# A change to a kernel

A Trainium2 kernel in Tile for eight cores. Each change is traced through the code before it is run; then its result is given, and at the end why.

## The inputs

From the reference program:

~~~python
D_MODEL = 2048
BATCH = 1
SEQ = 256
DEPTH = 2
PLE_DIM = 256
D_FF = 4 * D_MODEL
N_EVEN = (DEPTH + 1) // 2
N_ODD = DEPTH // 2
NORM_EPS = 1e-6
POOL_WINDOWS = (2, 4, 8, 16)
POOL_GROUP = D_MODEL // 16
POOL_WIDTH = POOL_GROUP * len(POOL_WINDOWS)
GLA_HEADS = 4
GLA_WIDTH = D_MODEL - POOL_WIDTH
GLA_DV = GLA_WIDTH // GLA_HEADS
GLA_DK = GLA_DV // 2
GLA_QK = GLA_HEADS * GLA_DK
GLA_GATE_RANK = 16
GLA_TAU = 16.0
GLA_CHUNK = 64
EVEN_SPLITS = (POOL_WIDTH, POOL_WIDTH + GLA_QK, POOL_WIDTH + 2 * GLA_QK,
               POOL_WIDTH + 2 * GLA_QK + GLA_WIDTH, POOL_WIDTH + 2 * GLA_QK + 2 * GLA_WIDTH)
EVEN_IN = POOL_WIDTH + 2 * GLA_QK + 2 * GLA_WIDTH + GLA_GATE_RANK
EVEN_MIX = POOL_WIDTH + GLA_WIDTH
RWKV_HEAD = 64
RWKV_WIDTH = D_MODEL // 2
RWKV_HEADS = RWKV_WIDTH // RWKV_HEAD
RWKV_DECAY_RANK = 64
RWKV_A_RANK = 64
RWKV_GATE_RANK = 160
RWKV_IN = 3 * RWKV_WIDTH + RWKV_DECAY_RANK + RWKV_A_RANK + RWKV_GATE_RANK
RWKV_LN_EPS = 64e-5
DIL_HEAD = 128
~~~

The reference program's inputs, by name, type and shape, before any split over the cores:

~~~text
x: bfloat16 [1, 256, 2048]
p: bfloat16 [2, 1, 256, 256]
norm_mix_pre: bfloat16 [2, 2048]
norm_mix_post: bfloat16 [2, 2048]
norm_ffn_pre: bfloat16 [2, 2048]
norm_ffn_post: bfloat16 [2, 2048]
ev_w_in: bfloat16 [1, 2048, 5136]
ev_w_out: bfloat16 [1, 2048, 2048]
pool_w: bfloat16 [1, 4, 128, 128]
pool_scale: bfloat16 [1, 512]
gla_gate_w2: bfloat16 [1, 16, 768]
gla_gate_b: bfloat16 [1, 768]
gla_norm: bfloat16 [1, 384]
od_w_in: bfloat16 [1, 2048, 6432]
od_w_out: bfloat16 [1, 2048, 2048]
rwkv_mu: bfloat16 [1, 3360]
rwkv_w0: bfloat16 [1, 1024]
rwkv_w2: bfloat16 [1, 64, 1024]
rwkv_a0: bfloat16 [1, 1024]
rwkv_a2: bfloat16 [1, 64, 1024]
rwkv_g2: bfloat16 [1, 160, 1024]
rwkv_k_k: bfloat16 [1, 1024]
rwkv_k_a: bfloat16 [1, 1024]
rwkv_r_k: bfloat16 [1, 16, 64]
rwkv_ln_w: bfloat16 [1, 1024]
rwkv_ln_b: bfloat16 [1, 1024]
ffn_up: bfloat16 [2, 2048, 8192]
ffn_down: bfloat16 [2, 8192, 2048]
ple_proj: bfloat16 [2, 256, 2048]
ple_gate: bfloat16 [2, 2048, 2048]
ple_norm: bfloat16 [2, 2048]
~~~

## The kernel

This version passes the check below. Parts that the changes do not touch are left out, as marked.

~~~python
import contextlib
import numpy as np
from concourse import mybir, bass
A8 = ("core_a", "core_b", "hbm")
BF = mybir.dt.bfloat16
F32 = mybir.dt.float32
ALU = mybir.AluOpType
ACT = mybir.ActivationFunctionType
AX = mybir.AxisListType
GROUPS = [list(range(8))]
D = 2048
EPS = 1e-6
def input_shard_spec():
    return {
        "norm_mix_post": (None, A8),
        "norm_ffn_pre": (None, A8),
        "norm_ffn_post": (None, A8),
        "ple_norm": (None, A8),
        "ev_w_out": (None, None, A8),
        "od_w_out": (None, None, A8),
        "ffn_up": (None, None, A8),
        "ffn_down": (None, A8, None),
# ... lines 23 to 69 left out
    mult = (
        ((qi - kj) <= 128).astype(np.float64)
        + ((qi - kj) % 4 == 0)
        + ((qi - kj) % 16 == 0)
    ) * (kj <= qi)
# ... lines 75 to 78 left out
def kernel(tc, ins, outs):
# ... lines 80 to 94 left out
    ):
        cnt = [0]
        phase = [None]
        GLOBAL = set("xT R Rx Rb st allst tot rs_v XG0 XG1 xg0 xg1 sq ysb ptmp nv pv e4 gg projh xgp ygg pa pb0 pb1 pc pb_in".split())
        phases = contextlib.ExitStack()
        def enter(name):
            phases.close()
            phase[0] = phases.enter_context(tc.sbuf_pool(name=name, bufs=1))
        enter("mixer0")
        scopes = contextlib.ExitStack()
        def T(shape, dt=BF, tag=None, bufs=1, pool=None):
            cnt[0] += 1
            pool = pool or (sb if tag in GLOBAL else phase[0])
            return pool.tile(shape, dt, name=f"t{cnt[0]}_{tag or 'x'}", tag=tag or f"t{cnt[0]}", bufs=bufs)
        def ACC():
            cnt[0] += 1
            return pacc.tile([128, 512], F32, name=f"acc{cnt[0]}", tag="acc")
        def PS(dt=F32):
            cnt[0] += 1
            return pst.tile([128, 512 if dt == F32 else 1024], dt, name=f"ps{cnt[0]}", tag="ps")
        def mm(o, l, r, start=True, stop=True):
            return nc.tensor.matmul(o, l, r, start=start, stop=stop, skip_group_check=True)
        fill_bank = pfill.tile([128, 512], F32, name="fill_bank", tag="fill")
        def fill(n):
            for _ in range(n):
                mm(fill_bank[:], ones[:], ones[:, 0:1].to_broadcast([128, 512]))
        xga = [sb.tile([128, 8, 256], BF, name=f"xga{j}", tag=f"xga{j}") for j in range(2)]
        xgb = [sb.tile([128, 8, 256], BF, name=f"xgb{j}", tag=f"xgb{j}") for j in range(2)]
        ul = sb.tile([128, 8, 256], BF, name="ul", tag="ul")
        NST = 10
        stbuf = [sb.tile([128, 8, 2], F32, name=f"stb{i}", tag=f"stb{i}") for i in range(NST)]
        NSEM = NST + 2 * 14 + 2
# ... lines 127 to 129 left out
        def landing():
            turn[0] ^= 1
            return xga if turn[0] else xgb
        def bcast(dst, src, pattern, kind="repeat"):
            recv = cc.sems[nsem[0]]
            nsem[0] += 1
            inc = cc.remote_dma_broadcast_einops(dst, src, remote_sem=recv, **{kind: pattern})
            cc.wait_inc(recv, inc, acquire=[dst])
        flight = []
        gate_on = [None, 0]
        def gate_loads(inst, depth=3):
            gate_on[0], gate_on[1] = inst.ins.name, depth
        pv = nc.vector.partition_id()
        def load(dst, src, depth=3):
# ... lines 144 to 150 left out
            for name in after:
                tc.add_manual_dep(
# ... lines 153 to 158 left out
        def small(dst, src):
            nc.sync.dma_start(out=dst, in_=src)
        mats = cp.tile([128, 7 * 128], BF, name="mats")
# ... lines 162 to 170 left out
        identf = cp.tile([128, 128], F32, name="identf")
        xown = T([128, 2, 256], tag="xown")
        ones = cp.tile([128, 128], BF, name="ones")
        nc.vector.memset(ones[:], 1.0)
        cmat = cp.tile([128, 128], BF, name="cmat")
        onesf = cp.tile([128, 256], F32, name="onesf")
        nc.vector.memset(onesf[:], 1.0)
        neghalf = cp.tile([128, 4], F32, name="neghalf")
# ... lines 179 to 186 left out
        def wtile(name, width, tag=None):
            return wp.tile([128, 16, width], BF, name=name, tag=tag or name)
        def two(v):
            return v.rearrange("(t p) -> t p", p=128)
        def one(v):
            return v.rearrange("(t p) -> t p", t=1)
# ... lines 193 to 220 left out
        def prow(names, src, width=128):
            r = nrow[0]
            for i, nm in enumerate(names):
                rows[nm] = r + i
            small(pb_in[r : r + len(names), 0:width], src)
            nrow[0] += len(names)
# ... lines 227 to 231 left out
        wo_p = wp.tile([128, 4, 256], BF, name="wo_p", tag="wo_p")
        load(wo_p[:], ins["ev_w_out"][0][0:512].rearrange("(t p) f -> p t f", p=128))
        wo_g = wp.tile([96, 16, 256], BF, name="wo_g", tag="wo")
        load(wo_g[:], ins["ev_w_out"][0][512:2048].rearrange("(t p) f -> p t f", p=96))
        ups, downs = {}, {}
        def load_ups(l, which=range(4)):
            us = ins["ffn_up"][l].rearrange("(r j p) f -> p j r f", j=2, p=128)
            ups.setdefault(l, [])
            for j in range(2):
                for h in range(2):
                    if j * 2 + h not in which:
                        continue
                    t = wp.tile([128, 4, 1024], BF, name=f"up{l}{j}{h}", tag="ffn", bufs=7)
                    for q in range(2):
                        load(t[:, 2 * q : 2 * q + 2, :], us[:, j, h * 4 + 2 * q : h * 4 + 2 * q + 2, :])
                    ups[l].append(t)
        def load_downs(l, qs):
            ds_ = ins["ffn_down"][l].rearrange("(t p) f -> p t f", p=128)
            for q in qs:
                t = wp.tile([128, 2, 2048], BF, name=f"dn{l}{q}", tag="ffn", bufs=7)
                for e in range(2):
                    load(t[:, e, :], ds_[:, q * 2 + e, :])
                downs.setdefault(l, []).append(t)
        def load_ple(l):
            pj = wp.tile([128, 2, 256], BF, name=f"pj{l}", tag="pj", bufs=1)
            load(pj[:], ins["ple_proj"][l].rearrange("(t p) f -> p t f", p=128))
            pn = wp.tile([128, 2, 256], BF, name=f"pn{l}", tag="pn", bufs=1)
            load(pn[:], ins["p"][l][0].rearrange("(t p) f -> p t f", p=128))
            g = wp.tile([128, 16, 256], BF, name=f"pg{l}", tag="pg", bufs=1)
            for q in range(2):
                load(g[:, 8 * q : 8 * q + 8, :], ins["ple_gate"][l].rearrange("(t p) f -> p t f", p=128)[:, 8 * q : 8 * q + 8, :])
            return g, pj, pn
# ... lines 264 to 296 left out
        def nat_stats(parts, ncol=2):
            ps = PS()
            for t in range(2):
                for i, s in enumerate(parts):
                    P = s.shape[0]
                    mm(ps[:, t : t + 1], s[:, t * 128 : (t + 1) * 128], ones[0:P, 0:1], i == 0, i == len(parts) - 1)
            return ps
        last_st = [None]
        def gather_stats(parts):
            ps = nat_stats(parts)
            st = T([128, 2], F32, tag="st", bufs=2)
            last_st[0] = nc.vector.tensor_copy(st[:], ps[:, 0:2])
            allst = stbuf[nst[0]]
            nst[0] += 1
            bcast(allst[:], st[:], "R p f -> S p R f")
            return allst
        def total(allst):
            tot = T([128, 2], F32, tag="tot", bufs=2)
            nc.vector.tensor_reduce(tot[:], allst[:].rearrange("p r t -> p t r"), AX.X, ALU.add)
            return tot
        def rsqrt(dst, src, mul, eps, n=2):
            v = T([128, 4], F32, tag="rs_v", bufs=2)
            nc.vector.tensor_scalar(v[:, 0:n], src, mul, eps, ALU.mult, ALU.add)
            nc.gpsimd.tensor_tensor(dst, v[:, 0:n], neghalf[:, 0:n], ALU.pow)
        def row_bcast(r, P=128):
            ps = PS()
            for t in range(2):
                mm(ps[0:P, t * 128 : (t + 1) * 128], r[:, t : t + 1].to_broadcast([128, P]), identf[:])
            return ps
# ... lines 326 to 334 left out
        R = T([128, 2], F32, tag="R", bufs=2)
        rsqrt(R[:], ss0[:], 1.0 / D, EPS)
        XG = landing()
# ... lines 338 to 353 left out
        def own_x():
            tp = PS(BF)
            for j in range(2):
                for t in range(2):
                    nc.tensor.transpose(
                        tp[:, j * 256 + t * 128 : j * 256 + (t + 1) * 128], xown[:, t, j * 128 : (j + 1) * 128], ident
                    )
            xT = T([128, 2, 256], F32, tag="xT", bufs=2)
            nc.vector.tensor_copy(xT[:].rearrange("p j t -> p (j t)"), tp[:, 0:512])
            return xT
# ... lines 364 to 368 left out
        def load_params(l):
            n = 18 if l == 0 else nrow[0]
            pps = PS(BF)
            nc.tensor.transpose(pps[:, 0:n], pb_in[0:n, :], ident[0:n, 0:n])
            pbs[l] = T([128, 64], F32, tag=f"pb{l}")
            nc.vector.tensor_copy(pbs[l][:, 0:n], pps[:, 0:n])
        def P(name, i=0, n=128):
            if name in crows:
                return pc[0:n, crows[name] + i : crows[name] + i + 1]
            r = rows[name] + i
            return (pbs[1] or pbs[0])[0:n, r : r + 1]
        def P2(name):
            r = rows[name]
            return (pbs[1] or pbs[0])[:, r : r + 2]
        fill(4)
        rps = row_bcast(R)
        Rb = T([128, 256], F32, tag="Rb", bufs=2)
        nc.vector.tensor_copy(Rb[:], rps[:, 0:256])
        ORDER = [(j, r) for j in range(2) for r in range(8)]
        def projT(ps, w, c0, m, XG):
            for i, (j, r) in enumerate(ORDER):
                mm(ps, w[:, 2 * r + j, c0 : c0 + m], XG[j][:, r, :], i == 0, i == 15)
        def projN(ps, w, c0, n, XG, t):
            for i, (j, r) in enumerate(ORDER):
                mm(ps, XG[j][:, r, t * 128 : (t + 1) * 128], w[:, 2 * r + j, c0 : c0 + n], i == 0, i == 15)
        def norm_of(allst):
            v = T([128, 2], F32, tag="nv", bufs=2)
            nc.vector.tensor_scalar(v[:], total(allst)[:], 1.0 / D, EPS, ALU.mult, ALU.add)
            return v
        def prescale(xT, gnext):
            xgp = T([128, 2, 256], F32, tag="xgp")
            for j in range(2):
                nc.gpsimd.tensor_scalar(xgp[:, j, :], xT[:, j, :], P(gnext, j), None, ALU.mult)
            return xgp
        def send_xg(make):
            XG = landing()
            for j in range(2):
                xg = T([128, 256], tag=f"xg{j}", bufs=2)
                make(j, xg[:])
                bcast(XG[j][:], xg[:], "R p f -> S p R f")
            return XG
        def x_stats(xn_):
            sq = T([128, 2, 256], tag="sq", bufs=2)
            for j in range(2):
                nc.scalar.activation(sq[:, j, :], xn_[:, j, :], ACT.Square)
            return lambda: gather_stats([sq[:, 0, :], sq[:, 1, :]])
        def post_pre(yps, gpost, gnext, xT, e4=None):
            with tc.manual_schedule(engines={mybir.EngineType.Activation, mybir.EngineType.DVE}):
                return post_pre_(yps, gpost, gnext, xT, e4)
        def post_pre_(yps, gpost, gnext, xT, e4):
# ... lines 419 to 437 left out
            R = T([128, 2], F32, tag="R", bufs=2)
# ... lines 439 to 442 left out
            def make(j, dst):
                tmp = T([128, 256], F32, tag="ptmp", bufs=2)
                nc.vector.tensor_tensor(tmp[:], rb[:, 0:256], ygg[:, j, :], ALU.mult)
                nc.vector.tensor_tensor(dst, tmp[:], xgp[:, j, :], ALU.add)
            XG = send_xg(make)
# ... lines 448 to 453 left out
        def ffn_ple(l, xT, XG, xst, last):
            enter(f"ffn{l}")
            accs = [ACC() for _ in range(4)]
            H = T([128, 8, 256], tag="H")
# ... lines 458 to 486 left out
            for j in range(2):
                snd = T([128, 8, 256], tag="snd", bufs=2)
                for dp in range(4):
                    if j == 1 and dp == 3:
                        red = mm(fill_bank[:, 0:256], ident, recvs[0][:, 0, :])
                        XA = landing()
                        for jj in range(2):
                            xa = T([128, 256], tag=f"xg{jj}", bufs=2)
                            i_ = nc.vector.tensor_scalar(xa[:], xT[:, jj, :], P(f"ple_norm{l}", jj), None, ALU.mult)
                            tc.add_manual_dep(
# ... lines 497 to 567 left out
            def gate_mm(ps, X, j, m):
                for r in range(8):
                    mm(
                        ps[:, m * 256 : (m + 1) * 256],
                        pg[:, 2 * r + j, m * 128 : (m + 1) * 128],
                        X[j][:, r, :],
                        j == 0 and r == 0 and m == 0,
                        j == 1 and r == 7,
                    )
# ... lines 577 to 581 left out
            R = T([128, 2], F32, tag="R", bufs=2)
            nc.gpsimd.tensor_tensor(R[:], v[:], neghalf[:, 0:2], ALU.pow)
            YG = landing()
# ... lines 585 to 617 left out
            def gate(m):
                z = T([128, 256], F32, tag="zz", bufs=2)
                nc.vector.tensor_tensor(z[:], gpb[:, m * 256 : (m + 1) * 256], rr[:], ALU.mult)
                nc.vector.tensor_tensor(z[:], z[:], ta[:, m, :], ALU.add)
                nc.scalar.activation(th[:, m, :], z[:], ACT.Tanh, scale=0.5)
            def update(m):
                gp = T([128, 256], F32, tag="gp", bufs=2)
                nc.vector.scalar_tensor_tensor(gp[:], th[:, m, :], 1.0, projh[:, m, :], ALU.add, ALU.mult)
                nc.vector.tensor_tensor(xn_[:, m, :], gp[:], xT[:, m, :], ALU.add)
# ... lines 627 to 636 left out
            with tc.manual_schedule(engines={mybir.EngineType.Activation, mybir.EngineType.DVE}):
                XG = landing()
# ... lines 639 to 652 left out
        def load_rest0():
            load_downs(0, range(4))
            ple[0] = load_ple(0)
            W1["kq"] = wtile("o_kq", 256, "w_k")
            W1["rv"] = wtile("o_rv", 256, "w_q")
            W1["lr"] = wload(wtile("o_lr", 36, "w_u"), pid * 36 + 3072, 36)
            W1["k"] = wload(W1["kq"], pid * 128 + 1024, 128)
            W1["r"] = wload(W1["rv"], pid * 128, 128)
            W1["v"] = wload(wtile("o_v", 128, "w_v"), pid * 128 + 2048, 128)
        def load_rest1():
            W1["kd"] = wload(wtile("o_kd", 128, "w_g"), pid * 128 + 3360 + 1024, 128)
            odd = T([128, 1024], F32, tag="oddc", pool=wp)
            load(odd[:], c_odd[:, :])
            W1["odd"] = odd
            W1["qd"] = wload(W1["kq"], pid * 128 + 3360, 128, 128)
            W1["vd"] = wload(W1["rv"], pid * 128 + 3360 + 2048, 128, 128)
        def wload(t, off, width, c0=0):
            ow = ins["od_w_in"][0].rearrange("(t p) f -> p t f", p=128)
            for h in range(2):
                load(t[:, h * 8 : h * 8 + 8, c0 : c0 + width], ow[:, h * 8 : h * 8 + 8, bass.ds(off, width)])
            return t, c0
# ... lines 674 to 700 left out
        UN = ul[:, :, 0:128]
# ... lines 702 to 713 left out
        nc.vector.tensor_tensor(Dd[:], Bc[:], Bc[:, :, 63:64].to_broadcast([96, 4, 128]), ALU.subtract)
        nc.vector.tensor_scalar(Dd[:], Dd[:], 1280.0, -1280.0, ALU.min, ALU.max)
        Eq = T([96, 2, 256], F32, tag="Eq")
        Ek = T([96, 2, 256], F32, tag="Ek")
        dflat = Dd[:].rearrange("p (d t) i -> p d (t i)", d=2)
        ff = T([96, 2], F32, tag="ff")
        nc.scalar.activation(ff[:], fx[:], ACT.Exp, scale=1.0 / 16)
        nc.scalar.activation(Ek[:], dflat, ACT.Exp, scale=-1.0 / 16)
        nc.scalar.activation(Eq[:], dflat, ACT.Exp, scale=1.0 / 16)
        Rb2 = Rb[0:96, :].unsqueeze(1).to_broadcast([96, 2, 256])
        kps = ACC()
        for d in range(2):
# ... lines 726 to 738 left out
        for d in range(2):
            nc.vector.tensor_scalar(q1[:, d, :], qh[:, d, 128:256], ff[:, d : d + 1], None, ALU.mult)
        vps = ACC()
        for t in range(2):
            projN(vps[:, t * 256 : t * 256 + 192], w_v, 0, 192, XG, t)
        vn = T([128, 2, 192], tag="vn")
        for t in range(2):
            nc.scalar.activation(vn[:, t, :], vps[:, t * 256 : t * 256 + 192], ACT.Copy, scale=R[:, t : t + 1])
        PM = T([128, 4, 256], tag="PM")
        pls = []
        for half in range(2):
# ... lines 750 to 757 left out
            pl = T([128, 512], tag="pl", bufs=2)
            nc.scalar.copy(pl[:], ps[:])
            pls.append(pl)
        aps = PS()
# ... lines 762 to 771 left out
        nc.vector.tensor_tensor(at0[:, 0:128], aps[:, 0:128], causal, ALU.mult)
        nc.scalar.copy(at0[:, 128:256], aps[:, 128:256])
        ops_ = ACC()
        for d in range(2):
            mm(ops_[0:96, d * 256 : (d + 1) * 256], vn[:, 0, d * 96 : (d + 1) * 96], at0[:], True, False)
            mm(ops_[0:96, d * 256 + 128 : (d + 1) * 256], vn[:, 1, d * 96 : (d + 1) * 96], at1[:], False, True)
        sqo = T([96, 2, 256], tag="sqo")
        nc.scalar.activation(sqo[:].rearrange("p d t -> p (d t)"), ops_[0:96, :], ACT.Square)
        allst = gather_stats([sqo[:, 0, :], sqo[:, 1, :]])
        gate_loads(last_st[0])
# ... lines 782 to 791 left out
        MX = [t[0:96] for t in landing()]
        def send_mx(d):
            mx = T([96, 256], tag="mx", bufs=2)
            i_ = nc.vector.tensor_tensor(mx[:], rbo[0:96, 0:256], og[:, d, :], ALU.mult)
            bcast(MX[d], mx[:], "R p f -> S p R f")
            return i_
        for d in range(2):
            nc.vector.tensor_tensor(gs[:, d, :], gps[d][0:96, 0:256], Rb[0:96, :], ALU.mult)
            nc.scalar.activation(thg[:, d, :], gs[:, d, :], ACT.Tanh, scale=0.5)
            if d == 1:
                rbo = row_bcast(Ro, 96)
# ... lines 803 to 818 left out
        for half in range(2):
# ... lines 820 to 823 left out
            for e in range(2):
                g = half * 2 + e
                nc.scalar.activation(PM[:, g, :], ps2[:, e * 256 : (e + 1) * 256], ACT.Copy, scale=P("pool_scale", g))
        xT = own_x()
        load_params(0)
# ... lines 829 to 847 left out
        enter("mixer1")
        o_lr, o_k, o_r, o_v = (W1[n] for n in ("lr", "k", "r", "v"))
        load_params(1)
        nc.vector.scalar_tensor_tensor(cmat[:], block, -1.0 / 64, ident, ALU.mult, ALU.add)
        def proj(w, n):
            ps = PS()
            projT(ps[0:n, 0:256], w[0], w[1], n, XG)
            return ps
        zsh = [T([128, 257], F32, tag=f"zsh{i}") for i in range(2)]
        for z in zsh:
            nc.gpsimd.memset(z[:, 0:1], 0.0)
        EL = T([128, 4, 65], F32, tag="EL")
        wde = T([128, 4, 65], F32, tag="wde")
        nc.gpsimd.memset(wde[:, :, 0:1], 0.0)
        one_at = T([128, 4, 65], F32, tag="one_at")
        nc.gpsimd.memset(one_at[:], 0.0)
        nc.gpsimd.memset(one_at[:, :, 0:1], 1.0)
        c05t = T([128, 1], F32, tag="c05t")
        nc.gpsimd.memset(c05t[:], -0.5 * float(np.exp(-0.5)))
        g2ps = PS()
        for s in range(5):
            mm(g2ps[:, 0:1], g2p[:, s, :], ones[0:36, 0:1], s == 0, s == 4)
        g2s = T([128, 1], F32, tag="g2s")
        nc.vector.tensor_copy(g2s[:], g2ps[:, 0:1])
        turn_z = [0]
        def shift(ps, n, muname, dst, eng=None):
            z = zsh[turn_z[0] % 2]
            turn_z[0] += 1
            nc.vector.tensor_tensor(z[0:n, 1:257], ps[0:n, 0:256], Rb[0:n, :], ALU.mult)
            dlt = T([128, 256], F32, tag="dsh", bufs=1)
            (eng or nc.vector).tensor_tensor(dlt[0:n, :], z[0:n, 0:256], z[0:n, 1:257], ALU.subtract)
            return nc.vector.scalar_tensor_tensor(dst, dlt[0:n, :], P(muname, 0, n), z[0:n, 1:257], ALU.mult, ALU.add)
        m1 = scopes.enter_context(contextlib.ExitStack())
        m1.enter_context(tc.manual_schedule(engines={mybir.EngineType.Activation, mybir.EngineType.DVE}))
        hw0 = T([128, 3], F32, tag="hw0")
        nc.vector.tensor_scalar(hw0[:, 2:3], P("k_a"), 0.5, None, ALU.mult)
        nc.vector.tensor_scalar(hw0[:, 0:1], P("w0"), 0.5, None, ALU.mult)
        nc.vector.tensor_scalar(hw0[:, 1:2], P("a0"), 0.5, None, ALU.mult)
        xst = xst()
        lrp = proj(o_lr, 36)
        lrs = T([128, 256], F32, tag="rp_s")[0:36]
        nc.scalar.copy(lrs, lrp[0:36, 0:256])
        nv = norm_of(xst)
        R = T([128, 2], F32, tag="Rx", bufs=2)
        nc.gpsimd.tensor_tensor(R[:], nv[:], neghalf[:, 0:2], ALU.pow)
        rps = row_bcast(R)
        Rb = T([128, 256], F32, tag="Rb", bufs=2)
        z_ = zsh[0]
        nc.vector.tensor_tensor(z_[0:36, 1:257], rps[0:36, 0:256], lrs, ALU.mult)
        nc.scalar.copy(Rb[:], rps[:, 0:256])
        turn_z[0] += 1
        dlt0 = T([128, 256], F32, tag="dsh", bufs=1)
        nc.vector.tensor_tensor(dlt0[0:36, :], z_[0:36, 0:256], z_[0:36, 1:257], ALU.subtract)
        lr = T([36, 256], tag="lr")
        gate_loads(
            nc.vector.scalar_tensor_tensor(lr[:], dlt0[0:36, :], P("mu_lr", 0, 36), z_[0:36, 1:257], ALU.mult, ALU.add)
        )
        LR = ul[0:36]
        bcast(LR, lr[:], "R p f -> S p R f")
        load_rest1()
        o_kd, o_qd, o_vd, odd = (W1[n] for n in ("kd", "qd", "vd", "odd"))
        cosT, sinT, logm = odd[:, 0:256], odd[:, 256:512], odd[:, 512:1024]
        wo1 = wp.tile([128, 16, 256], BF, name="wo1", tag="wo")
        for q in range(2):
            load(wo1[:, 8 * q : 8 * q + 8, :], ins["od_w_out"][0].rearrange("(t p) f -> p t f", p=128)[:, 8 * q : 8 * q + 8, :])
        load_ups(1)
        def proj_part(ps, w, lo, hi):
            for i, (j, r) in list(enumerate(ORDER))[lo:hi]:
                mm(ps, w[0][:, 2 * r + j, w[1] : w[1] + 128], XG[j][:, r, :], i == 0, i == 15)
        kT = T([128, 256], F32, tag="kT", bufs=1)
        rL = T([128, 2, 256], F32, tag="ysb")
        rT = rL[:, 0, :]
        shift(proj(o_k, 128), 128, "mu_k", kT[:])
        vps = ACC()
        proj_part(vps[:, 0:256], o_v, 0, 6)
        def head_nat(parts):
            ps = PS()
            for t in range(2):
                mm(ps[:, 2 * t : 2 * t + 2], parts[:, t * 128 : (t + 1) * 128], block[:, 0:128:64])
            return ps
        def head_row(r):
            ps = PS()
            for t in range(2):
                for h in range(2):
                    mm(
                        ps[64 * h : 64 * h + 64, t * 128 : (t + 1) * 128],
                        r[:, 2 * t + h : 2 * t + h + 1].to_broadcast([128, 64]),
                        identf[:],
                    )
            return ps
        c05 = -0.5 * float(np.exp(-0.5))
        lth = T([36, 2, 256], tag="lth")
        nc.scalar.activation(lth[:], LR[:, 0:2, :], ACT.Tanh)
        kk0 = T([128, 256], F32, tag="kk0")
        nc.vector.tensor_scalar(kk0[:], kT[:], P("k_k"), None, ALU.mult)
        sqk = T([128, 256], tag="sqk")
        nc.scalar.activation(sqk[:], kT[:], ACT.Square, scale=P("k_k"))
        wps = ACC()
        for s in range(3):
            mm(wps[:, 256:512], a2p[:, s, :], LR[:, 1 + s, :], s == 0, s == 2)
        for s in range(2):
            mm(wps[:, 0:256], w2p[:, s, :], lth[:, s, :], s == 0, s == 1)
        hs = head_nat(sqk)
        proj_part(vps[:, 0:256], o_v, 6, 16)
        lw = T([128, 256], F32, tag="lw")
        ga = T([128, 2, 256], F32, tag="ygg")
        gT = ga[:, 0, :]
        aT = ga[:, 1, :]
        nc.scalar.activation(lw[:], wps[:, 0:256], ACT.Tanh, bias=hw0[:, 0:1], scale=0.5)
        nc.scalar.activation(
            wde[:, :, 1:65], lw[:].rearrange("p (c i) -> p c i", c=4), ACT.Exp, bias=c05t[:, 0:1], scale=c05
        )
        nc.scalar.activation(aT, wps[:, 256:512], ACT.Tanh, bias=hw0[:, 1:2], scale=0.5)
        lsg = T([36, 5, 256], tag="lsg")
        nc.scalar.activation(lsg[:], LR[:, 3:8, :], ACT.Tanh, scale=0.5)
        ksum = T([128, 4], F32, tag="ksum")
        nc.vector.tensor_scalar(ksum[:], hs[:, 0:4], 1e-24, None, ALU.max)
        krs = T([128, 4], F32, tag="krs")
        nc.gpsimd.tensor_tensor(krs[:], ksum[:], neghalf[:], ALU.pow)
        kr = head_row(krs)
        nc.vector.tensor_tensor_scan(
            EL[:].rearrange("p c i -> p (c i)"),
            wde[:].rearrange("p c i -> p (c i)"),
            one_at[:].rearrange("p c i -> p (c i)"),
            0.0,
            ALU.mult,
            ALU.add,
        )
        km1 = T([128, 256], F32, tag="ptmp", bufs=2)
        nc.gpsimd.tensor_scalar(km1[:], aT, -1.0, hw0[:, 2:3], ALU.add, ALU.mult)
        vT = T([128, 256], tag="vT")
        rp = PS()
        proj_part(rp[:, 0:256], o_r, 0, 8)
        bb = T([128, 2, 256], F32, tag="projh")
        lgT, Bt = bb[:, 0, :], bb[:, 1, :]
        def rope_a(ps):
            s = T([128, 256], F32, tag="rp_s", bufs=1)
            nc.vector.tensor_tensor(s[:], ps[:, 0:256], Rb[:], ALU.mult)
            sbf = T([128, 256], tag="rp_b", bufs=1)
            nc.scalar.copy(sbf[:], s[:])
            b_ = T([128, 256], F32, tag="rp_c", bufs=1)
            nc.gpsimd.tensor_tensor(b_[:], s[:], cosT, ALU.mult)
            return b_, sbf
        def rope_b(b_, sbf, dst):
            p2 = PS()
            mm(p2[:, 0:256], rot, sbf[:])
            a_ = T([128, 256], F32, tag="rp_a", bufs=1)
            nc.vector.tensor_tensor(a_[:], p2[:, 0:256], sinT, ALU.mult)
            nc.vector.tensor_tensor(dst, a_[:], b_[:], ALU.add)
        def r4(ap):
            return ap.rearrange("p (c i) -> p c i", c=4)
        AR = T([128, 2, 2, 128], tag="AR")
        ARa = AR[:, :, 0, :].rearrange("p t (e i) -> p t e i", e=2)
        ARr = AR[:, :, 1, :].rearrange("p t (e i) -> p t e i", e=2)
        kkA = T([128, 256], F32, tag="Lp")
        nc.vector.scalar_tensor_tensor(kkA[:], aT, 1.0, kk0[:], ALU.add, ALU.mult)
        kkP = T([128, 4, 64], F32, tag="kk")
        nc.vector.scalar_tensor_tensor(kkP[:], r4(kk0[:]), -1.0, EL[:, :, 0:64], ALU.mult, ALU.mult)
        eN = T([128, 256], F32, tag="sm")
        nc.vector.reciprocal(r4(eN[:]), EL[:, :, 1:65])
        nc.vector.scalar_tensor_tensor(kkA[:], kkA[:], 0.5, eN[:], ALU.mult, ALU.mult)
        km = T([128, 256], F32, tag="km")
        nc.gpsimd.tensor_tensor(km1[:], km1[:], kT[:], ALU.mult)
        nc.gpsimd.tensor_tensor(km[:], km1[:], kT[:], ALU.add)
        nc.vector.tensor_tensor(
            AR[:, :, 0, :], kr[:, 0:256].rearrange("p (t i) -> p t i", t=2), kkP[:].rearrange("p (t e) i -> p t (e i)", e=2), ALU.mult
        )
        bh = T([128, 256], tag="bh")
        nc.vector.tensor_tensor(bh[:], kr[:, 0:256], kkA[:], ALU.mult)
        zv = zsh[0]
        nc.vector.tensor_tensor(zv[:, 1:257], vps[:, 0:256], Rb[:], ALU.mult)
        dlv = T([128, 256], F32, tag="dsh", bufs=1)
        nc.gpsimd.tensor_tensor(dlv[:], zv[:, 0:256], zv[:, 1:257], ALU.subtract)
        kh1 = T([128, 256], tag="kh1")
        nc.vector.tensor_tensor(kh1[:], km[:], eN[:], ALU.mult)
        kd = T([128, 256], tag="kd")
        combos = [(t, h) for h in range(2) for t in range(2)]
        def hp(h):
            return slice(64 * h, 64 * h + 64)
        def mk(m, n=2):
            return m.unsqueeze(1).to_broadcast([128, n, 128])
        MM = T([128, 2, 2, 2, 128], tag="MM")
        NKt = T([128, 4, 128], tag="NKt")
        RBK = T([128, 2, 4, 128], tag="RBK")
        pairmask = mats[:, 256:768].rearrange("p (a b i) -> p a b i", a=2, b=2)[:, :, 0:1, :].to_broadcast([128, 2, 2, 128])
        pbs_ = [ACC(), ACC()]
        for h in range(2):
            for t in range(2):
                ts_ = slice(t * 128, (t + 1) * 128)
                mm(pbs_[h][:, t * 128 : (t + 1) * 128], bh[hp(h), ts_], AR[hp(h), t, 0, :])
                mm(pbs_[h][:, (2 + t) * 128 : (3 + t) * 128], AR[hp(h), t, 0, :], bh[hp(h), ts_])
        pks = [PS(), PS()]
        for h in range(2):
            for t in range(2):
                ts_ = slice(t * 128, (t + 1) * 128)
                mm(pks[h][:, t * 128 : (t + 1) * 128], kh1[hp(h), ts_], AR[hp(h), t, 0, :])
        for h in range(2):
            nc.vector.tensor_tensor(
                MM[:, h], pbs_[h][:].rearrange("p (a t i) -> p a t i", a=2, t=2), pairmask, ALU.mult
            )
        Mt = [MM[:, h, 0, t, :] for t, h in combos]
        Mn = [MM[:, h, 1, t, :] for t, h in combos]
        nc.vector.scalar_tensor_tensor(vT[:], dlv[:], P("mu_v"), zv[:, 1:257], ALU.mult, ALU.add)
        for h in range(2):
            nc.vector.tensor_tensor(
                NKt[:, 2 * h : 2 * h + 2, :], pks[h][:, 0:256].rearrange("p (e i) -> p e i", e=2), mk(m_st), ALU.mult
            )
        proj_part(rp[:, 0:256], o_r, 8, 16)
        rsb = T([128, 256], F32, tag="rp_a")
        nc.scalar.copy(rsb[:], rp[:, 0:256])
        nat = {}
        tpn = PS(BF)
        for t in range(2):
            nc.tensor.transpose(tpn[:, t * 128 : (t + 1) * 128], bh[:, t * 128 : (t + 1) * 128], ident)
            nc.tensor.transpose(tpn[:, (2 + t) * 128 : (3 + t) * 128], kh1[:, t * 128 : (t + 1) * 128], ident)
        natbk = T([128, 4, 128], tag="nat_bk")
        nc.scalar.copy(natbk[:].rearrange("p t c -> p (t c)"), tpn[:, 0:512])
        natv = T([128, 2, 128], tag="nat_v")
        nat["v"], nat["b"], nat["k"] = natv, natbk[:, 0:2, :], natbk[:, 2:4, :]
        def centre_v():
            vcp = PS()
            for t in range(2):
                mm(vcp[:, t * 128 : (t + 1) * 128], vT[:, t * 128 : (t + 1) * 128], cmat[:])
            nc.scalar.copy(natv[:].rearrange("p t c -> p (t c)"), vcp[:, 0:256])
        def r_shift():
            z = zsh[1]
            nc.gpsimd.tensor_tensor(z[:, 1:257], rsb[:], Rb[:], ALU.mult)
            d_ = T([128, 256], F32, tag="dsh", bufs=1)
            nc.gpsimd.tensor_tensor(d_[:], z[:, 0:256], z[:, 1:257], ALU.subtract)
            nc.vector.scalar_tensor_tensor(rT, d_[:], P("mu_r"), z[:, 1:257], ALU.mult, ALU.add)
            nc.vector.tensor_tensor(
                ARr, rT.rearrange("p (t e i) -> p t e i", t=2, e=2), EL[:, :, 1:65].rearrange("p (t e) i -> p t e i", e=2), ALU.mult
            )
        def r_gram():
            for h in range(2):
                pr = PS()
                for t in range(2):
                    ts_ = slice(t * 128, (t + 1) * 128)
                    mm(pr[:, t * 128 : (t + 1) * 128], bh[hp(h), ts_], AR[hp(h), t, 1, :])
                    mm(pr[:, (2 + t) * 128 : (3 + t) * 128], kh1[hp(h), ts_], AR[hp(h), t, 1, :])
                nc.vector.tensor_tensor(RBK[:, h], pr[:].rearrange("p (e i) -> p e i", e=4), mk(m_sti, 4), ALU.mult)
        def gate_half():
            gg_ps = PS()
            for s in range(5):
                mm(gg_ps[:, 0:256], g2p[:, s, :], lsg[:, s, :], s == 0, s == 4)
            nc.vector.tensor_scalar(gT, gg_ps[:, 0:256], g2s[:, 0:1], 0.5, ALU.add, ALU.mult)
            nc.gpsimd.tensor_scalar(lgT, gT, P("ln_w"), None, ALU.mult)
        qd = T([128, 256], tag="qd")
        rkb = T([128, 256], tag="sqk")
        def bonus_in():
            rkm = T([128, 256], F32, tag="ptmp", bufs=2)
            nc.gpsimd.tensor_tensor(rkm[:], rT, km[:], ALU.mult)
            nc.gpsimd.tensor_scalar(rkb[:], rkm[:], P("r_k"), None, ALU.mult)
        PT = T([128, 2, 256], tag="PT")
        pns = []
        def dil_scores(t):
            n = 128 * (t + 1)
            sp = PS()
            mm(sp[:, 0:n], qd[:, t * 128 : (t + 1) * 128], kd[:, 0:n])
            sm = T([128, 256], F32, tag="sm", bufs=1)
            nc.vector.scalar_tensor_tensor(
                sm[:, 0:n], sp[:, 0:n], 128.0**-0.5, logm[:, t * 256 : t * 256 + n], ALU.mult, ALU.add
            )
            mx = T([128, 1], F32, tag="smx", bufs=2)
            nc.vector.tensor_reduce(mx[:], sm[:, 0:n], AX.X, ALU.max, negate=True)
            pe = T([128, 256], F32, tag="spe", bufs=1)
            ls = T([128, 1], F32, tag="sl", bufs=2)
            nc.scalar.activation(pe[:, 0:n], sm[:, 0:n], ACT.Exp, bias=mx[:, 0:1], accum_out=ls[:, 0:1])
            rl = T([128, 1], F32, tag="srl", bufs=2)
            nc.vector.reciprocal(rl[:], ls[:])
            pn_ = T([128, 256], tag="spn", bufs=2)
            nc.vector.tensor_scalar(pn_[:, 0:n], pe[:, 0:n], rl[:, 0:1], None, ALU.mult)
            pns.append(pn_)
        def dil_transpose(t):
            pn_ = pns[t]
            tp = PS(BF)
            for j in range(t + 1):
                nc.tensor.transpose(tp[:, j * 128 : (j + 1) * 128], pn_[:, j * 128 : (j + 1) * 128], ident)
            for j in range(t + 1):
                nc.scalar.copy(PT[:, j, t * 128 : (t + 1) * 128], tp[:, j * 128 : (j + 1) * 128])
        def dil_out():
            dps = PS()
            mm(dps[:, 0:256], vd[:, 0, :], PT[:, 0, :], True, False)
            mm(dps[:, 128:256], vd[:, 1, :], PT[:, 1, 128:256], False, True)
            do = T([128, 256], tag="do")
            nc.scalar.copy(do[:], dps[:, 0:256])
            bcast(DO[:], do[:], "R p f -> S p R f")
        DO, CO = landing()
        vd = T([128, 2, 128], tag="vd")
        def dil_values(t):
            vps = PS()
            projN(vps[:, 0:128], o_vd[0], o_vd[1], 128, XG, t)
            nc.scalar.activation(vd[:, t, :], vps[:, 0:128], ACT.Copy, scale=R[:, t : t + 1])
        def bonus_out():
            bps_ = PS()
            mm(bps_[:, 0:256], block, rkb[:])
            bon = T([128, 256], F32, tag="kk0")
            nc.vector.tensor_tensor(bon[:], bps_[:, 0:256], vT[:], ALU.mult)
            nc.vector.scalar_tensor_tensor(Bt, bon[:], P("ln_b"), gT, ALU.add, ALU.mult)
        xacc = ACC()
        for i, (t, h) in enumerate(combos):
            mm(xacc[:, i * 128 : i * 128 + 64], AR[:, t, 0, :], ident[:, hp(h)], i == 0, False)
        X = None
        for lev in range(6):
            if lev < 5:
                sqt = ACC()
                sqn = ACC() if lev < 4 else None
                for i in range(4):
                    mm(sqt[:, i * 128 : (i + 1) * 128], Mn[i], Mt[i])
                for i in range(4 if sqn is not None else 0):
                    mm(sqn[:, i * 128 : (i + 1) * 128], Mt[i], Mn[i])
                Mt2 = T([128, 4, 128], tag="Mtn", bufs=2)
                nc.vector.tensor_copy(Mt2[:].rearrange("p i s -> p (i s)"), sqt[:])
                if lev == 0:
                    centre_v()
                    for i, (t, h) in enumerate(combos):
                        mm(xacc[:, i * 128 + 64 : (i + 1) * 128], NKt[:, i, :], nat["v"][:, t, hp(h)], False, False)
                if sqn is not None:
                    Mn2 = T([128, 4, 128], tag="Mnn", bufs=2)
                    nc.scalar.copy(Mn2[:].rearrange("p i s -> p (i s)"), sqn[:])
                if lev == 0:
                    X = T([128, 4, 128], tag="X", bufs=2)
                    nc.scalar.copy(X[:].rearrange("p i s -> p (i s)"), xacc[:])
                    r_shift()
                    kps_ = PS()
                    proj_part(kps_[:, 0:256], o_kd, 0, 8)
            for i in range(4):
                mm(xacc[:, i * 128 : (i + 1) * 128], Mt[i], X[:, i, :], False, lev == 5)
            Xn = T([128, 4, 128], tag="X", bufs=2)
            nc.scalar.copy(Xn[:].rearrange("p i s -> p (i s)"), xacc[:])
            X = Xn
            if lev == 0:
                proj_part(kps_[:, 0:256], o_kd, 8, 16)
                kds = rope_a(kps_)
            elif lev == 1:
                r_gram()
                bonus_in()
                qps_ = PS()
                proj_part(qps_[:, 0:256], o_qd, 0, 6)
                rope_b(*kds, kd[:])
            elif lev == 2:
                proj_part(qps_[:, 0:256], o_qd, 6, 16)
                qds = rope_a(qps_)
            elif lev == 3:
                gate_half()
                rope_b(*qds, qd[:])
            elif lev == 4:
                dil_scores(0)
                bonus_out()
            if lev < 5:
                Mt = [Mt2[:, i, :] for i in range(4)]
                if sqn is not None:
                    Mn = [Mn2[:, i, :] for i in range(4)]
        RBt = [RBK[:, h, t, :] for t, h in combos]
        RKt = [RBK[:, h, 2 + t, :] for t, h in combos]
        qps1 = PS()
        for t in range(2):
            for h in range(2):
                i = 2 * h + t
                mm(qps1[hp(h), t * 128 : (t + 1) * 128], X[:, i, 0:64], RBt[i])
# ... lines 1208 to 1223 left out
        dil_values(0)
        pend = [EL[:, c, 64:65] for c in range(4)]
        Z = T([128, 64], tag="Z", bufs=3)
        nc.vector.tensor_scalar(Z[:], fhp[0][:, 64:128], pend[0], None, ALU.mult)
# ... lines 1228 to 1230 left out
        for c in (1, 2):
            b0 = (c // 2) * 128
            nc.scalar.copy(Ft[:, c, :], fhp[c % 2][:, b0 : b0 + 64])
            nc.scalar.activation(Hs[:, c, :], fhp[c % 2][:, b0 + 64 : b0 + 128], ACT.Copy, scale=pend[c])
        nc.vector.tensor_tensor(Qt[:], qps1[:, 0:256].rearrange("p (t i) -> p t i", t=2), AR[:, :, 1, :], ALU.add)
        yT = ACC()
# ... lines 1237 to 1242 left out
        for c in range(3):
            if c > 0:
# ... lines 1245 to 1249 left out
                Z = Zn
            else:
                dil_scores(1)
            if c == 1:
                dil_values(1)
# ... lines 1255 to 1264 left out
        sqy = T([128, 256], tag="sqy")
        nc.scalar.activation(sqy[:], yT[:, 0:256], ACT.Square)
        At = T([128, 256], F32, tag="lw")
        nc.vector.tensor_tensor(At[:], yT[:, 0:256], lgT, ALU.mult)
        hv = head_nat(sqy)
        yr = T([128, 4], F32, tag="yr")
        rsqrt(yr[:], hv[:, 0:4], 1.0 / 64, 64e-5, 4)
# ... lines 1272 to 1304 left out
        XO = landing()
# ... lines 1306 to 1311 left out
~~~

## The check

Each version is built for the chip and then run in the instruction-level simulator with its race detector on. The run must end, and the outputs must be finite and agree with the reference within bounds. A version can fail by a data race, a semaphore race, a deadlock, NaN or inf, wrong values, a read of memory that it has not written, or a refusal by the build. The simulator fills memory that was never written with NaN and refuses most reads of bytes that still belong to an earlier tile. Tile gives a tile its slot at its first write; tiles of one tag take their slots in the order in which the code first writes them, while other ready work may be reordered; a deadlock over slots is found when the kernel is built.

## Change 1, to the kernel above

~~~diff
--- before.py
+++ after.py
@@ -857,13 +857,6 @@
         for z in zsh:
             nc.gpsimd.memset(z[:, 0:1], 0.0)
         EL = T([128, 4, 65], F32, tag="EL")
-        wde = T([128, 4, 65], F32, tag="wde")
-        nc.gpsimd.memset(wde[:, :, 0:1], 0.0)
-        one_at = T([128, 4, 65], F32, tag="one_at")
-        nc.gpsimd.memset(one_at[:], 0.0)
-        nc.gpsimd.memset(one_at[:, :, 0:1], 1.0)
-        c05t = T([128, 1], F32, tag="c05t")
-        nc.gpsimd.memset(c05t[:], -0.5 * float(np.exp(-0.5)))
         g2ps = PS()
         for s in range(5):
             mm(g2ps[:, 0:1], g2p[:, s, :], ones[0:36, 0:1], s == 0, s == 4)
@@ -939,42 +932,41 @@
         lth = T([36, 2, 256], tag="lth")
         nc.scalar.activation(lth[:], LR[:, 0:2, :], ACT.Tanh)
         kk0 = T([128, 256], F32, tag="kk0")
-        nc.vector.tensor_scalar(kk0[:], kT[:], P("k_k"), None, ALU.mult)
-        sqk = T([128, 256], tag="sqk")
-        nc.scalar.activation(sqk[:], kT[:], ACT.Square, scale=P("k_k"))
+        nc.gpsimd.tensor_scalar(kk0[:], kT[:], P("k_k"), None, ALU.mult)
         wps = ACC()
         for s in range(3):
             mm(wps[:, 256:512], a2p[:, s, :], LR[:, 1 + s, :], s == 0, s == 2)
         for s in range(2):
             mm(wps[:, 0:256], w2p[:, s, :], lth[:, s, :], s == 0, s == 1)
-        hs = head_nat(sqk)
-        proj_part(vps[:, 0:256], o_v, 6, 16)
         lw = T([128, 256], F32, tag="lw")
         ga = T([128, 2, 256], F32, tag="ygg")
         gT = ga[:, 0, :]
         aT = ga[:, 1, :]
         nc.scalar.activation(lw[:], wps[:, 0:256], ACT.Tanh, bias=hw0[:, 0:1], scale=0.5)
-        nc.scalar.activation(
-            wde[:, :, 1:65], lw[:].rearrange("p (c i) -> p c i", c=4), ACT.Exp, bias=c05t[:, 0:1], scale=c05
-        )
+        sqk = T([128, 256], tag="sqk")
+        nc.scalar.activation(sqk[:], kT[:], ACT.Square, scale=P("k_k"))
+        proj_part(vps[:, 0:256], o_v, 6, 12)
+        hs = head_nat(sqk)
+        proj_part(vps[:, 0:256], o_v, 12, 16)
         nc.scalar.activation(aT, wps[:, 256:512], ACT.Tanh, bias=hw0[:, 1:2], scale=0.5)
+        L = T([128, 4, 64], F32, tag="L")
+        ksum = T([128, 4], F32, tag="ksum")
+        for c in range(4):
+            nc.vector.tensor_tensor_scan(
+                L[:, c, :], onesf[:, 0:64], lw[:, c * 64 : (c + 1) * 64], 0.0, ALU.add, ALU.add
+            )
+            if c == 2:
+                nc.vector.tensor_scalar(ksum[:], hs[:, 0:4], 1e-24, None, ALU.max)
+        eN = T([128, 256], F32, tag="sm")
+        nc.scalar.activation(EL[:, :, 1:65], L[:], ACT.Exp, scale=c05)
+        nc.scalar.activation(eN[:], L[:].rearrange("p c i -> p (c i)"), ACT.Exp, scale=-c05)
+        krs = T([128, 4], F32, tag="krs")
+        nc.gpsimd.tensor_tensor(krs[:], ksum[:], neghalf[:], ALU.pow)
+        km1 = T([128, 256], F32, tag="ptmp", bufs=2)
+        nc.gpsimd.tensor_scalar(km1[:], aT, -1.0, hw0[:, 2:3], ALU.add, ALU.mult)
         lsg = T([36, 5, 256], tag="lsg")
         nc.scalar.activation(lsg[:], LR[:, 3:8, :], ACT.Tanh, scale=0.5)
-        ksum = T([128, 4], F32, tag="ksum")
-        nc.vector.tensor_scalar(ksum[:], hs[:, 0:4], 1e-24, None, ALU.max)
-        krs = T([128, 4], F32, tag="krs")
-        nc.gpsimd.tensor_tensor(krs[:], ksum[:], neghalf[:], ALU.pow)
         kr = head_row(krs)
-        nc.vector.tensor_tensor_scan(
-            EL[:].rearrange("p c i -> p (c i)"),
-            wde[:].rearrange("p c i -> p (c i)"),
-            one_at[:].rearrange("p c i -> p (c i)"),
-            0.0,
-            ALU.mult,
-            ALU.add,
-        )
-        km1 = T([128, 256], F32, tag="ptmp", bufs=2)
-        nc.gpsimd.tensor_scalar(km1[:], aT, -1.0, hw0[:, 2:3], ALU.add, ALU.mult)
         vT = T([128, 256], tag="vT")
         rp = PS()
         proj_part(rp[:, 0:256], o_r, 0, 8)
@@ -999,13 +991,16 @@
         AR = T([128, 2, 2, 128], tag="AR")
         ARa = AR[:, :, 0, :].rearrange("p t (e i) -> p t e i", e=2)
         ARr = AR[:, :, 1, :].rearrange("p t (e i) -> p t e i", e=2)
+        zv = zsh[0]
+        nc.vector.tensor_tensor(zv[:, 1:257], vps[:, 0:256], Rb[:], ALU.mult)
         kkA = T([128, 256], F32, tag="Lp")
         nc.vector.scalar_tensor_tensor(kkA[:], aT, 1.0, kk0[:], ALU.add, ALU.mult)
+        dlv = T([128, 256], F32, tag="dsh", bufs=1)
+        nc.vector.tensor_tensor(dlv[:], zv[:, 0:256], zv[:, 1:257], ALU.subtract)
         kkP = T([128, 4, 64], F32, tag="kk")
         nc.vector.scalar_tensor_tensor(kkP[:], r4(kk0[:]), -1.0, EL[:, :, 0:64], ALU.mult, ALU.mult)
-        eN = T([128, 256], F32, tag="sm")
-        nc.vector.reciprocal(r4(eN[:]), EL[:, :, 1:65])
         nc.vector.scalar_tensor_tensor(kkA[:], kkA[:], 0.5, eN[:], ALU.mult, ALU.mult)
+        nc.vector.scalar_tensor_tensor(vT[:], dlv[:], P("mu_v"), zv[:, 1:257], ALU.mult, ALU.add)
         km = T([128, 256], F32, tag="km")
         nc.gpsimd.tensor_tensor(km1[:], km1[:], kT[:], ALU.mult)
         nc.gpsimd.tensor_tensor(km[:], km1[:], kT[:], ALU.add)
@@ -1014,10 +1009,6 @@
         )
         bh = T([128, 256], tag="bh")
         nc.vector.tensor_tensor(bh[:], kr[:, 0:256], kkA[:], ALU.mult)
-        zv = zsh[0]
-        nc.vector.tensor_tensor(zv[:, 1:257], vps[:, 0:256], Rb[:], ALU.mult)
-        dlv = T([128, 256], F32, tag="dsh", bufs=1)
-        nc.gpsimd.tensor_tensor(dlv[:], zv[:, 0:256], zv[:, 1:257], ALU.subtract)
         kh1 = T([128, 256], tag="kh1")
         nc.vector.tensor_tensor(kh1[:], km[:], eN[:], ALU.mult)
         kd = T([128, 256], tag="kd")
@@ -1036,6 +1027,11 @@
                 ts_ = slice(t * 128, (t + 1) * 128)
                 mm(pbs_[h][:, t * 128 : (t + 1) * 128], bh[hp(h), ts_], AR[hp(h), t, 0, :])
                 mm(pbs_[h][:, (2 + t) * 128 : (3 + t) * 128], AR[hp(h), t, 0, :], bh[hp(h), ts_])
+        natv = T([128, 2, 128], tag="nat_v")
+        vcp = PS()
+        for t in range(2):
+            mm(vcp[:, t * 128 : (t + 1) * 128], vT[:, t * 128 : (t + 1) * 128], cmat[:])
+        nc.scalar.copy(natv[:].rearrange("p t c -> p (t c)"), vcp[:, 0:256])
         pks = [PS(), PS()]
         for h in range(2):
             for t in range(2):
@@ -1047,7 +1043,6 @@
             )
         Mt = [MM[:, h, 0, t, :] for t, h in combos]
         Mn = [MM[:, h, 1, t, :] for t, h in combos]
-        nc.vector.scalar_tensor_tensor(vT[:], dlv[:], P("mu_v"), zv[:, 1:257], ALU.mult, ALU.add)
         for h in range(2):
             nc.vector.tensor_tensor(
                 NKt[:, 2 * h : 2 * h + 2, :], pks[h][:, 0:256].rearrange("p (e i) -> p e i", e=2), mk(m_st), ALU.mult
@@ -1062,13 +1057,7 @@
             nc.tensor.transpose(tpn[:, (2 + t) * 128 : (3 + t) * 128], kh1[:, t * 128 : (t + 1) * 128], ident)
         natbk = T([128, 4, 128], tag="nat_bk")
         nc.scalar.copy(natbk[:].rearrange("p t c -> p (t c)"), tpn[:, 0:512])
-        natv = T([128, 2, 128], tag="nat_v")
         nat["v"], nat["b"], nat["k"] = natv, natbk[:, 0:2, :], natbk[:, 2:4, :]
-        def centre_v():
-            vcp = PS()
-            for t in range(2):
-                mm(vcp[:, t * 128 : (t + 1) * 128], vT[:, t * 128 : (t + 1) * 128], cmat[:])
-            nc.scalar.copy(natv[:].rearrange("p t c -> p (t c)"), vcp[:, 0:256])
         def r_shift():
             z = zsh[1]
             nc.gpsimd.tensor_tensor(z[:, 1:257], rsb[:], Rb[:], ALU.mult)
@@ -1159,7 +1148,6 @@
                 Mt2 = T([128, 4, 128], tag="Mtn", bufs=2)
                 nc.vector.tensor_copy(Mt2[:].rearrange("p i s -> p (i s)"), sqt[:])
                 if lev == 0:
-                    centre_v()
                     for i, (t, h) in enumerate(combos):
                         mm(xacc[:, i * 128 + 64 : (i + 1) * 128], NKt[:, i, :], nat["v"][:, t, hp(h)], False, False)
                 if sqn is not None:
@@ -1177,27 +1165,28 @@
             nc.scalar.copy(Xn[:].rearrange("p i s -> p (i s)"), xacc[:])
             X = Xn
             if lev == 0:
-                proj_part(kps_[:, 0:256], o_kd, 8, 16)
+                proj_part(kps_[:, 0:256], o_kd, 8, 12)
+            elif lev == 1:
+                proj_part(kps_[:, 0:256], o_kd, 12, 16)
                 kds = rope_a(kps_)
-            elif lev == 1:
                 r_gram()
                 bonus_in()
+            elif lev == 2:
                 qps_ = PS()
-                proj_part(qps_[:, 0:256], o_qd, 0, 6)
+                proj_part(qps_[:, 0:256], o_qd, 0, 8)
                 rope_b(*kds, kd[:])
-            elif lev == 2:
-                proj_part(qps_[:, 0:256], o_qd, 6, 16)
+            elif lev == 3:
+                proj_part(qps_[:, 0:256], o_qd, 8, 16)
                 qds = rope_a(qps_)
-            elif lev == 3:
+            elif lev == 4:
                 gate_half()
                 rope_b(*qds, qd[:])
-            elif lev == 4:
-                dil_scores(0)
-                bonus_out()
             if lev < 5:
                 Mt = [Mt2[:, i, :] for i in range(4)]
                 if sqn is not None:
                     Mn = [Mn2[:, i, :] for i in range(4)]
+        dil_scores(0)
+        bonus_out()
         RBt = [RBK[:, h, t, :] for t, h in combos]
         RKt = [RBK[:, h, 2 + t, :] for t, h in combos]
         qps1 = PS()
~~~

### Trace

1. The diff in order.
 - Hunk 1 (mixer1 setup): deletes tiles `wde`, `one_at`, `c05t` and their GpSimd memsets. `EL = T([128, 4, 65], F32, tag="EL")` stays.
 - Hunk 2: `kk0` goes to GpSimd; `sqk`/`hs` move later; the `o_v` projection splits 6-12-16; `wde` and the 65-wide scan into `EL` go; a new tile `L` [128,4,64] is filled by four scans; `EL[:, :, 1:65]` and `eN` (tag `sm`) come from two Exp activations; `ksum`, `krs`, `km1`, `lsg` shift.
 - Hunks 3 and 4: `zv`, `dlv` (tag `dsh`, now DVE) and `vT` move before `AR`; the reciprocal goes.
 - Hunks 5 to 7: `vcp`/`natv` move before `pks`, one extra PS tile there; `centre_v` disappears.
 - Hunks 8 and 9: the centre call goes; the level loop re-spreads `kps_`, `qps_`, rope, gate; `dil_scores(0)` and `bonus_out()` follow the loop.

2. Hunk 1, names. Does anything still use the deleted names? `c05t` was read only by the deleted Exp into `wde`; `wde` and `one_at` only by the deleted scan. `c05` itself stays defined above `lth`. No dangling name.

3. Hunk 2, the arithmetic. Before, chunk c held `wde[:, c, 0]` = 0 with `one_at[:, c, 0]` = 1, so the scan restarted: `EL[:, c, 0]` = 0·state + 1 = 1. Then `EL[:, c, i]` = the product of exp(c05·lw + c05) over i steps. Now each `tensor_tensor_scan(L[:, c, :], onesf[:, 0:64], lw[:, c * 64 : (c + 1) * 64], 0.0, ALU.add, ALU.add)` sums 1 + lw from zero, for c = 0 on columns 0:64, c = 1 on 64:128, c = 3 on 192:256. Exp with scale c05 gives the same product at index 1..64. `eN` with scale -c05 is the reciprocal. With lw at most 1 the sum is at most 128, and c05 is about -0.303, so `eN` is at most about exp(38.8), finite in fp32. `onesf` is memset whole at the start.

4. Hunk 2, coverage of `EL`. The old scan wrote all 4·65 = 260 columns. The new writer is `nc.scalar.activation(EL[:, :, 1:65], L[:], ACT.Exp, scale=c05)`: flat columns 1..64, 66..129, 131..194, 196..259. Not covered: 0, 65, 130, 195, one per chunk. Does another line write them? From `enter("mixer1")` to the read, the code is printed without a gap, and the lines after the `EL` allocation now go straight to `g2ps = PS()`. The removed memsets addressed `wde[:, :, 0:1]`, `one_at` and `c05t`, never `EL`. No writer of `EL[:, :, 0:1]` exists.

5. Who reads those columns? `nc.vector.scalar_tensor_tensor(kkP[:], r4(kk0[:]), -1.0, EL[:, :, 0:64], ALU.mult, ALU.mult)` reads index 0 of every chunk: flat columns 0, 65, 130, 195, on all 128 partitions. The other readers avoid them: `r_shift` takes `EL[:, :, 1:65]`, `pend` takes `EL[:, c, 64:65]`. So this one read meets bytes that the tile `EL` has never had written. It is unconditional and on DVE, whose order is fixed by `manual_schedule`.

6. What lies there? Tag `EL` is not in `GLOBAL`, so its pool is `phase[0]`, opened by `enter("mixer1")` after `phases.close()` released the previous phase's pool. The bytes therefore come from space that an earlier phase's tiles could have used. Either they still carry an earlier tile's marks, and the read is refused, or they were never written and hold NaN. Both are a read of bytes not written under the name `EL`. Were it let through as NaN, `kkP` would carry it into `AR[:, :, 0, :]`, then `pbs_`, `MM` and `X`.

7. Hunk 2, engines. `nc.gpsimd.tensor_scalar(kk0[:], kT[:], P("k_k"), None, ALU.mult)` has SBUF operands only (`kT`, `pbs`), so the rule that GpSimd cannot touch PSUM (the Trainium skill, PSUM page) is kept. `ksum` reads PSUM `hs` on DVE, one PSUM input. `zv` reads `vps` as its one PSUM input. The scans read two SBUF tensors that start at partition 0, so they share a start quadrant.

8. The `vps` group: parts 0-6, 6-12, 12-16 still issue i = 0 with start and i = 15 with stop. `head_nat(sqk)` between them writes a PS tile, while `vps` is an ACC tile; two live tiles do not share a bank, so the start flags of `hs` cannot clear the bits under `vps`. Sound.

9. Hunks 3 and 4. `zv` is `zsh[0]`, last read by the `mu_k` shift, which DVE finished issuing earlier; Tile tracks the write-after-read. `dsh` has one slot: the shift's `dlt` is read into `kT` before `dlv` is written, and `dlv` is read by `vT` before `r_shift` takes `dsh` again. The `sm` slot holds `eN` until `kh1`, and `dil_scores(0)` takes it after the level loop. Slot order holds.

10. Hunk 5, ordering. ACT order is `lw`, `sqk`, `aT`, `EL`, `eN`, `lsg`, then the `natv` copy, then `rsb`. Could that copy close a cycle with DVE? It needs `vcp`, hence `vT` and, in PE's fixed order, the `pbs_` matmuls ahead of it, hence the first write of `AR` and `bh`; DVE up to there needs in this stretch `lw`, `hs`, `vps`, `aT`, `kk0`, `EL`, `eN` and `kr`, all issued before the copy on ACT or produced elsewhere without it. There is no cycle. The `pst` slot count is in left-out lines; `vcp` is freed by a copy that needs neither `pks` nor `rp`, so it does not wait on a later PS tile. `natv` is written before the level-0 read `nat["v"][:, t, hp(h)]`.

11. Hunk 9, the levels. `kps_` takes 0-8 and 8-12 at level 0, 12-16 at level 1, then `rope_a`. `kds` is consumed by `rope_b` at level 2, before `rope_a(qps_)` at level 3 rewrites the single-slot `rp_b` and `rp_c`. `qps_` takes 0-8 at level 2 and 8-16 at level 3. `gate_half` and `rope_b(*qds, qd[:])` are at level 4, so `gT` and `qd` exist before `dil_scores(0)` and `bonus_out()`. At level 5 nothing is added. `bon` takes slot `kk0` after `kkA` and `kkP` read it. These moves hold.

12. Weighing. The one fault is the missing value 1 in `EL[:, :, 0:1]`, which the deleted `wde`/`one_at` scan used to supply. It is certain on every schedule, and is met at the `kkP` instruction, before any NaN could reach an output. The other moves close. The forecast is a read of memory that was never written for this tile; a NaN report is the less likely form of the same fault.

Verdict before the run: it reads memory that it has not written, or goes out of bounds (chance of passing: 3 in 100).

### Result

The version read memory that it had not written, or went out of bounds.

~~~text
concourse.bass_interp.WorkerFailure: Worker process crashed during simulation: 1 (exit code 1), 2 (exit code 1), 3 (exit code 1), 4 (exit code 1), 5 (exit code 1), 6 (exit code 1), 7 (exit code 1), 8 (exit code 1)
Worker 1 raised RuntimeError: Attempt to read data for sbuf tensor t179_EL_1403 (id: 175) accessed memory that's potentially conflicting with
- t108_H_812 (line 108, id: 112)
(The other workers' errors are in this exception's `raised`, and on stderr.)
~~~

## Trying a fix

Steps 4 to 6 found this fault. The message's `t179_EL_1403` is the tile `EL`, and `t108_H_812` is `H` of the earlier `ffn0` pool, whose bytes still lie under the four unwritten columns 0, 65, 130 and 195 that `kkP` reads. They need the value 1.

~~~diff
--- before.py
+++ after.py
@@ -858,4 +858,5 @@
             nc.gpsimd.memset(z[:, 0:1], 0.0)
         EL = T([128, 4, 65], F32, tag="EL")
+        nc.gpsimd.memset(EL[:, :, 0:1], 1.0)
         g2ps = PS()
         for s in range(5):
~~~

The memset writes index 0 of all four chunks on 128 partitions, and the Exp fills 1 to 64, so `EL[:, :, 0:64]` is wholly written with the values of the old scan. No tile is added, and the memset precedes every reader. What remains is a second fault hidden so far: the extra PS tile for `vcp`, whose slot count is in left-out lines, or the re-spread levels. Steps 8 to 11 found both sound. Chance of passing: 88 in 100.

The patched version passed the check.

The run confirms that the missing value in index 0 of each chunk was the fault; the patched version was not run on a chip. The patch cures it and keeps the whole change, at the cost of one small GpSimd memset. The same memset on DVE would be another place. "under the four unwritten columns" says too much: the message does not say in which of the four the bytes of `H` lay. "the extra PS tile for `vcp`" is inexact too, as is "one extra PS tile there" in step 1: `centre_v` already took that tile once, at level 0, and the change only takes it earlier, before `pks`.

## Why change 1 failed

The check refuses most reads of bytes that still belong to an earlier tile. In the passing kernel one scan wrote all of `EL`, its zero in `wde` and its 1 in `one_at` supplying each chunk's first value, so no reader met older bytes. On a chip, by the code, `kkP` would take leftover bytes as fp32 factors and feed them through `AR` into wrong values (not run).

The trace in hindsight. The forecast was right, and for the true cause. Steps 4 and 5 decided it.

Step 9 is false in "`zsh[0]`, last read by the `mu_k` shift". The `lr` chain takes `zsh[0]` by name and raises `turn_z[0]` to 1, so the `mu_k` shift uses `zsh[1]`. The last read of `zsh[0]` before `zv` is the `scalar_tensor_tensor` that writes `lr`. The conclusion stands. Step 1 is inexact in saying that `zv`, `dlv` and `vT` move before `AR`: their lines stand after the `AR = T(...)` line and before the first write of `AR`.

Step 6 left open stale bytes or NaN; the message settles stale bytes. Step 10 left the `pst` slot count to left-out lines, and step 5's list of `EL` readers covers printed lines; the patched version clears the slot doubt for the build and simulator.

To carry over. When a scan that wrote a whole tile is replaced by a write to a slice of it, list the columns the new write leaves out and check every remaining reader's slice against them, since the old scan may have supplied a boundary value such as the 1 here.
